# A change to a kernel

A Trainium2 kernel in raw Bass. Each change is traced through the code before it is run; then its result is given, and at the end why.

## The inputs

From the reference program:

~~~python
D_MODEL = 1024
BATCH = 1
SEQ = 256
DEPTH = 2
N_A_LAYERS = DEPTH // 2
N_B_LAYERS = DEPTH - N_A_LAYERS
N_DENSE = (DEPTH + 1) // 2
N_MOE = DEPTH // 2
HEAD_DIM = 64
N_HEADS = D_MODEL // HEAD_DIM
LORA_DECAY = 64
LORA_ICLR = 64
LORA_VRES = 32
LORA_GATE = 160
GN_EPS = 64e-5
LN_EPS = 1e-5
MOBA_BLOCK = 256
MOBA_TOPK = 3
QUERY_CHUNK = 64
D_FF = 2816
N_EXPERTS = 8
TOP_K_EXPERTS = 2
D_FF_EXPERT = 3584
DEEPNORM_ALPHA = (2.0 * DEPTH) ** 0.25
DEEPNORM_BETA = (8.0 * DEPTH) ** -0.25
GRID_W = 64
CTX_LEN = 256
EPS = 1e-6
NEG_INF = -1e30
NA_HEADS = 8
NA_HEAD_DIM = 64
NA_WIN_ROWS = 8
NA_WIN_COLS = 16
NA_WIDTH = NA_HEADS * NA_HEAD_DIM
ML_HEADS = 4
ML_HEAD_DIM = 128
ML_WIDTH = ML_HEADS * ML_HEAD_DIM
ML_CHUNK = 128
ML_CONV = 3
ML_GATES = 4 * ML_HEADS
EVEN_IN = 3 * NA_WIDTH + 4 * ML_WIDTH + ML_GATES
EVEN_OUT = NA_WIDTH + ML_WIDTH
MLA_HEADS = 16
MLA_NOPE = 64
MLA_ROPE = 32
MLA_V = 64
MLA_QK_DIM = MLA_NOPE + MLA_ROPE
MLA_Q_RANK = 256
MLA_KV_RANK = 128
def setup_inputs(seed=0):
    out = dict(first_inputs(seed))
    for name, value in second_inputs(seed + 1).items():
        if name != "x":
            out[name + "_2"] = value
    return out
def setup_inputs(seed=0):
    import zlib
    import numpy as np
    out = dict(_drawn_inputs(seed))
    spreads = {}
    factors = {'rwkv_decay_w1': 8.0,
     'rwkv_decay_w2': 8.0,
     'rwkv_iclr_a0': 5.005,
     'rwkv_iclr_a1': 4.636,
     'rwkv_iclr_a2': 4.84,
     'rwkv_k_k': 4.723,
     'rwkv_k_a': 4.995,
     'rwkv_gn_g': 4.918,
     'rwkv_gn_b': 8.0,
     'ffn_conv_b_2': 4.297,
     'ev_conv_b_2': 8.0,
     'ev_rpb_2': 8.0,
     'od_q_norm_g_2': 8.0,
     'od_kv_norm_g_2': 3.126}
    for name, (base, spread) in spreads.items():
        noise = np.random.default_rng([zlib.crc32(name.encode()), seed]).standard_normal(out[name].shape)
        drawn = base * np.exp(spread * noise) if base else spread * noise
        out[name] = jnp.asarray(drawn.astype(out[name].dtype))
    for name, factor in factors.items():
        out[name] = (out[name] * factor).astype(out[name].dtype)
    return out
~~~

## The kernel

This version passes the check below. Parts that the changes do not touch are left out, as marked.

~~~python
import math
from contextlib import ExitStack
import concourse.bass as bass
from concourse import mybir
F32 = mybir.dt.float32
U32 = mybir.dt.uint32
F32R = mybir.dt.float32r
ALU = mybir.AluOpType
ACT = mybir.ActivationFunctionType
AX = mybir.AxisListType.X
P = 128
D = 1024
KT = D // P
T = 256
# ... lines 15 to 25 left out
    def up(self, by=1):
        self.n += by
        return self.h, by
    def at(self, k):
        return self.h, self.base + k
    def now(self):
        return self.h, self.n
class Kern:
    def __init__(self, nc, ctx, ins, out):
# ... lines 35 to 40 left out
        self.dve, self.act, self.pool = Sig(sem("dve_chain")), Sig(sem("act_chain")), Sig(sem("pool_chain"))
        self.free_sigs = [Sig(sem(f"signal{n}")) for n in range(14)]
        self.load = Sig(sem("small_loads"))
        self.dense_gated, self.dense_hid, self.dense_added, self.dense_flipped, self.dense_turned = (
            Sig(sem(f"dense_{n}")) for n in ("gated", "hidden", "added", "flipped", "turned"))
# ... lines 46 to 67 left out
        self.ps = [ctx.enter_context(nc.psum_tensor(f"bank{b}", [P, 512], F32)) for b in range(8)]
        self.plan, self.taken, self.issued, self.later = [], 0, 0, []
        self.ident = sb("ident", [P, P])
        self.ones = sb("ones", [P, P])
# ... lines 72 to 154 left out
    def __init__(self, K, st, chunks, depth, rows=None, over=None, bufs=None):
        self.K, self.first, self.rows = K, K.taken, rows and (*rows, 0, None)[0:4] if rows and len(rows) == 2 else rows
# ... lines 157 to 168 left out
    def at(self, c, i):
        return c % self.depth * 2 + i
    def act_half(self, act):
        K = self.K
# ... lines 173 to 189 left out
        K = self.K
# ... lines 191 to 203 left out
def linear_cols(K, jobs, zero=None, late=None):
# ... lines 205 to 257 left out
    bank = lambda c, h: K.ps[c % 3 * 2 + h][:, :]
# ... lines 259 to 309 left out
def mm_rows(K, pe, x, kts, first=True, final=True, banks=(0, 1, 2, 3), tts=TT):
# ... lines 311 to 326 left out
    for tt in range(tts):
# ... lines 328 to 331 left out
def linear_rows(K, x, kts, evac, tts=TT, after=None, sqrts=None, root_bufs=(), depth=2, loads=(), tail=None):
# ... lines 333 to 336 left out
        K.tile = K.free_sigs[10]
        K.tile.base = K.tile.n
# ... lines 339 to 398 left out
def to_cols(K, rows, cols, tiles, tts=TT, evac=None, width=P, zero=None):
# ... lines 400 to 454 left out
def gated_ffn(K, x, hid, chunks, over, tail, conv=None, late=None, base=0):
# ... lines 456 to 469 left out
        K.tile = K.free_sigs[10]
        K.tile.base = K.tile.n
# ... lines 472 to 611 left out
def rwkv_front(K, units, cols, bones, hsel, bonus, dstate, edge, loads):
    nc, i = K.nc, K.i
    V, A = nc.vector, nc.scalar
    S = K.front
# ... lines 616 to 628 left out
    def up(ins, name):
        return ins.then_inc(S[name].h, 1)
    def at(name, n):
        return S[name].h, n
    with ExitStack() as st:
# ... lines 634 to 648 left out
        with K.begin() as block:
            @block.tensor
            def _(pe):
# ... lines 652 to 664 left out
                pe.wait_ge(*at("mixed", 1))
                low_rank(0, w1s, mix_w, 0, 64)
                pe.wait_ge(*at("mixed", 2))
                low_rank(1, a1s, mix_a, 0, 64)
                pe.wait_ge(*at("mixed", 3))
# ... lines 670 to 692 left out
                pe.wait_ge(*at("mixed", 4))
# ... lines 694 to 696 left out
                pe.wait_ge(*at("mixed", 5))
# ... lines 698 to 708 left out
                pe.wait_ge(*at("mixed", 6))
# ... lines 710 to 727 left out
            def _(act):
# ... lines 729 to 745 left out
                for j in range(KT):
                    last = A.activation(kmod[:, j, :], aT[:, j, :], ACT.Identity, bias=omk[:, j:j + 1],
                                        scale=k_a[:, j:j + 1])
# ... lines 749 to 752 left out
                act.wait_ge(*at("mixed", 6))
# ... lines 754 to 785 left out
            def _(dve):
# ... lines 787 to 825 left out
                dve.wait_ge(*at("grown", 1))
# ... lines 827 to 843 left out
def rwkv(K, h1, turned):
    nc, i = K.nc, K.i
    with ExitStack() as st:
        S = lambda *s: scratch(K, st, *s)
        units, = S([P, 14, CH])
        unit = lambda n, pat="p (j t) -> p j t", **kw: units[:, n, :].rearrange(pat, **kw)
        cols, = S([P, 5, KT])
# ... lines 851 to 863 left out
        yT, xr = unit(2, j=KT), unit(3, j=TT)
        to_cols(K, lambda tt, j: yr[:, tt, j * P:(j + 1) * P], lambda j, tt: yT[:, j, tt * P:(tt + 1) * P], KT)
        project_post_norm(K, st, yT, range(KT), xr, h1, 0, turned, 3, depth=1, loads=[(xr, i["x_rows"])])
class Modulation:
    def __init__(self, K, pairs, before, mod, bank=4):
        self.K, self.first, self.pairs, self.before, self.mod, self.bank = K, K.paired, pairs, before, mod, bank
# ... lines 870 to 874 left out
        K, nc, mod = self.K, self.K.nc, self.mod
# ... lines 876 to 893 left out
        K = self.K
# ... lines 895 to 899 left out
        K = self.K
# ... lines 901 to 904 left out
def norm_rows(K, st, rows, n, more=()):
    V = K.nc.vector
    g, b = scratch(K, st, [P, D], [P, D])
    K.later = [(g[:, :], K.i["ln_g"][n].partition_broadcast(P)), (b[:, :], K.i["ln_b"][n].partition_broadcast(P)), *more]
    def step(dve, m):
        if m == 0:
            dve.wait_ge(*K.load.at(16 * (2 + len(more))))
        tt = m % TT
        K.v(dve, V.tensor_tensor(rows[:, tt, :], rows[:, tt, :], (g if m < TT else b)[:, :], ALU.mult if m < TT else ALU.add))
    return step
def post_norm(K, st, chunks, x, out, n, cols, pairs, loads=(), base=0):
    nc, i = K.nc, K.i
    V = nc.vector
    S = K.passing
# ... lines 919 to 924 left out
    def tail(_, done, room=None):
        extra = Modulation(K, pairs, chunks, mod, 4 - base)
        bank = lambda tt, q: K.ps[base + 2 * tt + q]
        spare = K.ps[7 - base]
        def tensor(pe):
# ... lines 930 to 938 left out
            nc.tensor.transpose(spare[:, 0:2 * KT], lines[:, :], K.ident[0:2 * KT, 0:2 * KT]).then_inc(*gained.up())
# ... lines 940 to 972 left out
        def vector(dve):
# ... lines 974 to 985 left out
            def scale(tt):
# ... lines 987 to 1004 left out
def project_post_norm(K, st, hT, kts, x, out, n, cols, pairs, depth=2, loads=()):
    tail, loads = post_norm(K, st, len(kts) // 2, x, out, n, cols, pairs, loads)
    linear_rows(K, hT, kts, None, depth=depth, loads=loads, tail=tail)
def wkv(K, AR, Bt, Kt, vr, G0, G1, G2, G3, Dm, DTs, Wm, tri, level, Brow, Krow, Sbd, dstate, bones, yr, gr, bonus, gg, gb, small):
    nc = K.nc
    V = nc.vector
    S = K.wkv
    XV, SV = AR[:, :, 0, 0, :], AR[:, :, 0, 1, :]
    G = (G0, G1, G2, G3)
    def up(ins, name):
        return ins.then_inc(S[name].h, 1)
# ... lines 1016 to 1023 left out
    with K.begin() as block:
# ... lines 1025 to 1202 left out
        def _(dve):
            def norm(tt, n):
                mean, var = small[:, 0, :], small[:, 1, :]
                y = yr[:, tt, :].rearrange("p (h e) -> p h e", h=16)
                sq = Brow[:, :].rearrange("p (h e) -> p h e", h=16)
                by_head = lambda a: bc(a.unsqueeze(2), [P, 16, 64])
                t = vr[:, 0, :]
                if n == 0:
                    K.v(dve, V.reduce_sum(mean, y, AX))
                    K.v(dve, V.tensor_scalar(mean, mean, 1.0 / 64, None, ALU.mult))
                elif n == 1:
                    K.v(dve, V.tensor_tensor(y, y, by_head(mean), ALU.subtract))
                elif n == 2:
                    K.v(dve, V.tensor_tensor(sq, y, y, ALU.mult))
                elif n == 3:
                    K.v(dve, V.reduce_sum(var, sq, AX))
                    up(V.tensor_scalar(var, var, 1.0 / 64, 64e-5, ALU.mult, ALU.add), "norm_ask")
                elif n == 4:
                    dve.wait_ge(S["norm_root"].h, tt + 1)
                    K.v(dve, V.reciprocal(var, var))
                    K.v(dve, V.tensor_tensor(y, y, by_head(var), ALU.mult))
                elif n == 5:
                    K.v(dve, V.tensor_tensor(yr[:, tt, :], yr[:, tt, :], gg, ALU.mult))
                elif n == 6:
                    K.v(dve, V.tensor_tensor(yr[:, tt, :], yr[:, tt, :], t, ALU.add))
                    K.v(dve, V.tensor_tensor(yr[:, tt, :], yr[:, tt, :], gr[:, tt, :], ALU.mult))
                elif n == 7:
                    dve.wait_ge(S["norm_loaded"].h, 32)
                    K.v(dve, V.tensor_tensor(t.rearrange("p (h e) -> p h e", h=16),
                                             vr[:, tt, :].rearrange("p (h e) -> p h e", h=16),
                                             by_head(bonus[:, tt, :]), ALU.mult))
                else:
                    K.v(dve, V.tensor_tensor(t, t, gb, ALU.add))
# ... lines 1236 to 1340 left out
def attention(K, st, units, outs, room=None):
    nc = K.nc
    V = nc.vector
    N, NG = len(units), len(outs)
# ... lines 1345 to 1348 left out
    scored, ready, expd, turned, copied, applied, divided, flipped, landed = K.sig(9)
    end = lambda u: u - 6 >= 0 and (u - 6) % 8 == 7 and (u - 6) // 8 < NG
    flip_at = lambda u: u - 8 >= 0 and (u - 8) % 8 == 7 and (u - 8) // 8 < NG
    with K.begin() as block:
        @block.tensor
        def _(pe):
# ... lines 1355 to 1381 left out
            def flip(g):
                pe.wait_ge(*divided.at(g + 1))
                if g:
                    pe.wait_ge(*landed.at(g))
                for m in range(4):
                    last = nc.tensor.transpose(K.ps[7][:, m * P:(m + 1) * P], heads[:, g % 2, m * P:(m + 1) * P],
                                               K.ident[:, :])
                last.then_inc(*flipped.up())
# ... lines 1390 to 1399 left out
        def _(dve):
# ... lines 1401 to 1405 left out
            def divide(g):
                dve.wait_ge(*applied.at(8 * g + 8))
                if g >= 2:
                    dve.wait_ge(*flipped.at(g - 1))
                s = total[:, 8 * g:8 * g + 8]
                K.v(dve, V.reciprocal(s, s))
                V.tensor_tensor(heads[:, g % 2, :].rearrange("p (h e) -> p h e", h=8),
                                K.ps[5 + g % 2][:, :].rearrange("p (h e) -> p h e", h=8),
                                bc(s.unsqueeze(2), [P, 8, 64]), ALU.mult).then_inc(*divided.up())
# ... lines 1415 to 1423 left out
        def _(act):
            for u in range(N + 9):
# ... lines 1426 to 1431 left out
                if flip_at(u):
                    g = (u - 8) // 8
                    act.wait_ge(*flipped.at(g + 1))
# ... lines 1435 to 1456 left out
        bank = lambda c, h: K.ps[c % 3][:, h * T:(h + 1) * T]
# ... lines 1458 to 1537 left out
def causal_attention(K, hT, h2, h3, turned, loads):
    i = K.i
    with ExitStack() as st:
# ... lines 1541 to 1544 left out
        one, low = (st.enter_context(K.nc.sbuf_tensor(f"s{K.uniq}_{n}", [P, P], F32R)) for n in ("one", "causal"))
# ... lines 1546 to 1562 left out
        project_post_norm(K, st, oT, range(KT), h2, h3, 2, turned, 3, loads=loads)
CAP = 96
# ... lines 1565 to 1567 left out
WIDE = FE // 512
# ... lines 1569 to 1580 left out
def moe(K, hT, h3, h4, tables, lines, y_at):
    nc, i = K.nc, K.i
    V = nc.vector
    with ExitStack() as st:
        acc = h4
        rt, low, tri, iota = tables
        S = K.routed
# ... lines 1588 to 1598 left out
        with K.begin() as block:
            @block.tensor
            def _(pe):
# ... lines 1602 to 1610 left out
                nc.tensor.matmul(K.ps[1][:, NE:2 * NE], K.ones[:, :], rank[:, 0, :], start=True, stop=False)
                nc.tensor.matmul(K.ps[1][:, NE:2 * NE], tri[:, :], rank[:, 1, :], start=False, stop=True)
                nc.tensor.matmul(K.ps[1][:, 2 * NE:3 * NE], K.ones[:, :], rank[:, 0, :], start=True, stop=False)
                nc.tensor.matmul(K.ps[1][:, 2 * NE:3 * NE], K.ones[:, :], rank[:, 1, :], start=False, stop=True)\
# ... lines 1615 to 1677 left out
        with K.begin() as block:
# ... lines 1679 to 1700 left out
            def _(sp):
                first = K.taken
                def fill(e, n):
                    sp.wait_ge(K.used.h, e * PER + (first + n + 1))
                    row = ROWS[(n + R) % PER] + (n + R) // PER * PER
                    sp.dma_start(K.ring[:, (first + n) % R, :], i["moe_w"][e * PER + row] if isinstance(e, int) else
                                 i["moe_w"][bass.ds(e * PER + row, 1)].rearrange("o p c -> p (o c)"))\
# ... lines 1708 to 1717 left out
def dense_experts(K, hT, acc, gates, st, u0):
    nc = K.nc
    V = nc.vector
    sg, hrow, hidT = scratch(K, st, [P, TT, 512], [P, TT, 512], [P, 4, T])
    gated, hready, added, tready, turned = K.dense_gated, K.dense_hid, K.dense_added, K.dense_flipped, K.dense_turned
    def tensor(pe):
        first, wave = K.taken, PER // R
        with pe.Fori(0, NE) as e:
# ... lines 1726 to 1750 left out
            for s in range(WIDE):
# ... lines 1752 to 1757 left out
                for q in range(4):
                    for tt in range(TT):
                        last = nc.tensor.transpose(K.ps[4 + q // 2][:, (q % 2 * TT + tt) * P:(q % 2 * TT + tt + 1) * P],
                                                   hrow[:, tt, q * P:(q + 1) * P], K.ident[:, :])
# ... lines 1762 to 1777 left out
    def vector(dve):
        with dve.Fori(0, NE) as e:
            for s in range(WIDE):
# ... lines 1781 to 1783 left out
                for tt in range(TT):
                    last = V.tensor_tensor(hrow[:, tt, :], sg[:, tt, :], K.ps[6 + tt][:, :], ALU.mult)
                last.then_inc(hready.h, 1)
            dve.wait_ge(K.used.h, e * PER + (u0 + PER))
            for tt in range(TT):
                for h in range(2):
                    a = acc[:, tt, h * 512:(h + 1) * 512]
                    last = V.scalar_tensor_tensor(a, K.ps[tt * 2 + h][:, :], gates[:, tt, bass.ds(e, 1)], a,
# ... lines 1792 to 1795 left out
def routed_experts(K, hT, h3, acc, gates, slot, iota, st, first, y_at):
# ... lines 1797 to 1800 left out
    sg, hrow = (hT[0:CAP, 4 * n:4 * n + 4, :].rearrange("p k t -> p (k t)").rearrange("p (b n) -> p b n", b=2) for n in range(2))
# ... lines 1802 to 1811 left out
    S = K.routed
    N = len(PAIRS)
# ... lines 1814 to 1816 left out
    gate, up, flip = K.ps[0][0:CAP, :], K.ps[1][0:CAP, :], K.ps[4][:, 0:4 * CAP]
# ... lines 1818 to 1825 left out
    def gather(pe, e):
# ... lines 1827 to 1829 left out
        for tt in range(TT):
            nc.tensor.transpose(K.ps[7][0:CAP, tt * P:(tt + 1) * P], pick[:, tt, :], K.ident[:, :])
# ... lines 1832 to 1837 left out
    def tensor(pe):
# ... lines 1839 to 1849 left out
        def flips(e, s):
# ... lines 1851 to 1853 left out
            for q in range(4):
                last = nc.tensor.transpose(K.ps[4][:, q * CAP:(q + 1) * CAP],
                                           hrow[:, (e * WIDE + s) % 2, q * P:(q + 1) * P], K.ident[0:CAP, 0:CAP])
            last.then_inc(S["flipped"].h, 1)
        for e in range(NE):
            for p, (kind, s) in enumerate(PAIRS):
                n, step = e * N + p, e * WIDE + s
                b = n % DEEP
                if kind == "d":
                    pe.wait_ge(S["low"].h, step + 1)
                    if s == 0 and e:
                        pe.wait_ge(S["kept_low"].h, e)
                    for i in range(2):
                        pe.wait_ge(K.used.h, u0 + 2 * n + i + 1)
                        for q in range(2):
                            k = 2 * i + q
                            for h in range(2):
                                c = slice(k * D + h * 512, k * D + (h + 1) * 512)
                                for m, (xs, ws) in enumerate(((tlo, whi), (thi, wlo), (thi, whi))):
                                    last = nc.tensor.matmul(K.ps[2 + h][0:CAP, :], xs[:, step % 2, k, :], ws[:, b, c],
# ... lines 1874 to 1877 left out
                else:
                    o, read = (gate, "gated") if kind == "g" else (up, "hidden")
                    if step:
                        pe.wait_ge(S[read].h, step)
# ... lines 1882 to 1913 left out
    def scalar(act):
        def after(n):
            e, p = divmod(n, N)
            kind, s = PAIRS[p]
            step = e * WIDE + s
            act.wait_ge(S["done"].h, n + 1)
            if kind == "g":
                if step >= 2:
                    act.wait_ge(S["hidden"].h, step - 1)
                nc.scalar.activation(sg[:, step % 2, :], gate, ACT.Silu).then_inc(S["gated"].h, 1)
# ... lines 1924 to 1929 left out
        def turned(n):
# ... lines 1931 to 1933 left out
            if (kind == "d" and s < WIDE - 1) or (kind, s) == ("g", 1):
                step = e * WIDE + t
                act.wait_ge(S["flipped"].h, step + 1)
                if step >= 2:
                    e2, t2 = divmod(step - 2, WIDE)
                    act.wait_ge(S["done"].h, e2 * N + AT["d", t2] + 1)
                nc.scalar.activation(thi[:, step % 2, :, :].rearrange("p q s -> p (q s)"), flip, ACT.Copy)\
# ... lines 1941 to 1960 left out
        for tt in range(TT):
# ... lines 1962 to 1969 left out
    def vector(dve):
        def after(n):
            e, p = divmod(n, N)
            kind, s = PAIRS[p]
            step = e * WIDE + s
            if kind == "u":
                dve.wait_ge(S["done"].h, n + 1)
                dve.wait_ge(S["gated"].h, step + 1)
                if step >= 2:
                    dve.wait_ge(S["flipped"].h, step - 1)
                V.tensor_tensor(hrow[:, step % 2, :], sg[:, step % 2, :], up, ALU.mult).then_inc(S["hidden"].h, 1)
# ... lines 1981 to 1986 left out
        def turned(n):
# ... lines 1988 to 1990 left out
            if (kind == "d" and s < WIDE - 1) or (kind, s) == ("g", 1):
                step = e * WIDE + t
                dve.wait_ge(S["turned"].h, step + 1)
                V.tensor_tensor(tlo[:, step % 2, :, :].rearrange("p q s -> p (q s)"), flip,
                                thi[:, step % 2, :, :].rearrange("p q s -> p (q s)"), ALU.subtract)\
# ... lines 1996 to 2034 left out
def adaln(K, x4, coef, grow, hT, loads):
    nc, i = K.nc, K.i
    V = nc.vector
    S = K.begun
    for s in S.values():
        s.base = s.n
    (tokens, gains, norm_ask, norm_root, normed, squared, summed, rooted, ready, turned, placed, gates_made, row_made,
     row_kept, cols_in, biases, kept, placed_low) = (
        S[n] for n in ("tokens", "gains", "norm_ask", "norm_root", "normed", "squared", "summed", "rooted", "ready", "turned",
                       "placed", "gates_made", "row_made", "row_kept", "cols_in", "biases", "kept", "placed_low"))
    at = lambda l, kind: K.columns[:, 6 * l + (KIND.index(kind) if l else kind)]
    ORDER = (2, 3, 0, 1)
    ab, ng = scratch(K, K.ctx, [P, 2, 4, KT], [P, 2, 4, KT])
    with ExitStack() as st:
# ... lines 2049 to 2053 left out
        bank = lambda n, q: K.ps[2 * (n % 2) + q]
# ... lines 2055 to 2062 left out
        with K.begin() as block:
            @block.tensor
            def _(pe):
# ... lines 2066 to 2076 left out
                def row(hr):
# ... lines 2078 to 2081 left out
                    for m in range(4):
                        last = nc.tensor.matmul(K.ps[7][:, m * P:(m + 1) * P],
                                                bc(gcol[:, hr // 2, hr % 2 * 4 + m:hr % 2 * 4 + m + 1], [P, P]),
                                                K.ident[:, :], start=True, stop=True)
                    last.then_inc(*row_made.up())
                pe.wait_ge(*cols_in.at(48))
                nc.tensor.matmul(K.ps[7][:, 0:4 * KT], lines[:, :], K.ident[0:4 * KT, 0:4 * KT], start=True, stop=True)\
# ... lines 2089 to 2115 left out
            def _(dve):
# ... lines 2117 to 2127 left out
                def diagonals(a):
# ... lines 2129 to 2131 left out
                    for tt in range(a, a + 2):
                        V.tensor_scalar(diag[:, tt, :], K.ident[:, :], root[:, tt:tt + 1], None, ALU.mult)\
# ... lines 2134 to 2160 left out
                for tt in range(TT):
# ... lines 2162 to 2164 left out
                    K.v(dve, V.tensor_tensor(z, z, b_[:, :], ALU.add), normed)
# ... lines 2166 to 2174 left out
            def _(act):
                def square(tt):
                    act.wait_ge(*(normed.at(tt + 1) if tt < TT else tokens.at(16)))
# ... lines 2178 to 2189 left out
                def place(n):
                    tt = ORDER[n]
                    act.wait_ge(*turned.at(2 * n + 1))
                    for j in range(4):
                        last = nc.scalar.activation(hT[:, j, tt * P:(tt + 1) * P], bank(n, 0)[:, j * P:(j + 1) * P],
                                                    ACT.Identity, bias=coef[:, 0, 0, tt // TT, 1, j:j + 1],
                                                    scale=coef[:, 0, 0, tt // TT, 0, j:j + 1])
# ... lines 2197 to 2244 left out
def passage(K, st, done, x, tts, gates, nxt, room, base=0):
    nc = K.nc
    V = nc.vector
    S = K.passing
# ... lines 2249 to 2253 left out
    junk, scaled = room
# ... lines 2255 to 2258 left out
        for tt in range(tts):
# ... lines 2260 to 2266 left out
    def scalar(act):
# ... lines 2268 to 2283 left out
        def place(tt):
            act.wait_ge(*turned.at(2 * tt + 1))
            for j in range(4):
                last = nc.scalar.activation(hT[:, j, tt * P:(tt + 1) * P], K.ps[base + 2 * tt][:, j * P:(j + 1) * P], ACT.Identity,
                                            bias=coef[:, tt // TT, 1, j:j + 1], scale=coef[:, tt // TT, 0, j:j + 1])
# ... lines 2289 to 2311 left out
    def vector(dve):
# ... lines 2313 to 2318 left out
        for s in range(tts + (2 if nxt else 0)):
            if 0 < s < tts - 1:
                total(s + 1)
            if s < tts:
# ... lines 2323 to 2325 left out
                for h in range(2):
                    c = slice(h * 512, h * 512 + 512)
                    last = V.scalar_tensor_tensor(scaled[:, c], K.ps[base + 2 * s + h][:, :], r, gates[s // TT][:, c],
# ... lines 2329 to 2336 left out
            if s < tts:
                K.v(dve, V.tensor_tensor(x[:, s, :], x[:, s, :], scaled[:, 0:D], ALU.add), renewed)
            if nxt and 0 <= s - 1 < tts:
# ... lines 2340 to 2343 left out
                K.v(dve, V.tensor_scalar(diag[:, (s - 1) % 2, :], K.ident[:, :], r2, None, ALU.mult), ready)
# ... lines 2345 to 2352 left out
def conv_ffn(K, x, tts, hT, conv, gates, grow_at, nxt=None):
# ... lines 2354 to 2360 left out
def even_layer(K, late, x4, hT, gates, nxt):
    nc, i = K.nc, K.i
    V = nc.vector
    with ExitStack() as st:
# ... lines 2365 to 2369 left out
        yT = two(0)
# ... lines 2371 to 2378 left out
        K.later = [(cw[:, :, :], i["ev_conv_w"]), (cb[:, :], i["ev_conv_b"]), (gw[:, :, :], i["ev_w_gates"]),
                    (gb[:, :], i["ev_gate_b"].partition_broadcast(P)), (tri[:, :, :], i["ml_tri"]),
                    (mask[:, :, :], i["ml_mask"])]
        keep = lambda dst, f=1.0: lambda act, c, h, o: nc.scalar.activation(dst[:, 2 * c + h, :], o, ACT.Copy, scale=f)
# ... lines 2383 to 2386 left out
        K.later = [(b5[64 * (qr % 2):64 * (qr % 2) + 64, h, qr // 2, :, :],
                    i["rpb"][h, 7 - qr:11 - qr, :, :].rearrange("r q k -> q r k")) for qr in range(4) for h in range(8)]
# ... lines 2389 to 2394 left out
        neighbourhood(K, naq, nak, nav, bias, yT, (hT[:, 0:4, :], hT[:, 4:8, :]))
        hrow = one(3)
        mlstm(K, raw, mlv, mlo, hrow, yT, hT, naq, units, u8, args, peak, mask, SEQ)
        inner.close()
        linear_rows(K, yT, range(KT), None, tts=4, depth=1, tail=lambda s, done: passage(
            K, s, done, x4, 4, gates, nxt, (one(2, t=512)[:, 0:2, :], units[:, 3, 0:D])))
def mlstm_gates(K, hT, outs, raw, spare, bias, window, gate, conv, tri, G8, lf, tmp, bb, tot, u8, args, m_st, peak, SEQ):
# ... lines 2402 to 2404 left out
    S = K.gating
# ... lines 2406 to 2408 left out
        S[n] for n in ("gated", "asked", "given", "summed", "u_made", "u_turned", "peaked", "peaks_back", "args_made",
                       "tapped", "active", "rows_kept", "m_made", "m_turned"))
# ... lines 2411 to 2414 left out
    order = (4, 5, 6, 7, 0, 1, 2, 3)
    flat = lambda a: a.rearrange("p d k h -> p (d k h)")
    with K.begin() as block:
        @block.tensor
        def _(pe):
# ... lines 2420 to 2425 left out
            for m in range(3):
                if m:
                    pe.wait_ge(*kept.at(m))
                for c in range(2):
# ... lines 2430 to 2435 left out
                    if (m, c) == (0, 1):
# ... lines 2437 to 2440 left out
                        nc.tensor.matmul(K.ps[6][:, 32:64], K.ones[:, :], flat(lf), start=True, stop=True)\
                            .then_inc(*summed.up())
                    if (m, c) == (1, 0):
                        pe.wait_ge(*u_made.at(1))
                        for d in range(2):
                            last = nc.tensor.transpose(K.ps[5][0:16, d * P:(d + 1) * P],
                                                       u8[:, d, :, :].rearrange("p k h -> p (k h)"), K.ident[:, :])
                        last.then_inc(*u_turned.up())
                    if (m, c) == (2, 0):
                        pe.wait_ge(*peaked.at(1))
                        for d in range(2):
                            nc.tensor.transpose(K.ps[4][:, 16 * d:16 * d + 16], run[1][:, d, data[d]], K.ident[0:16, 0:16])
                            last = nc.tensor.matmul(K.ps[4][:, 32 + 16 * d:48 + 16 * d], K.ones[0:16, :], diag[:, d, :],
                                                    start=True, stop=True)
                        last.then_inc(*peaks_back.up())
                    if (m, c) == (2, 1):
                        pe.wait_ge(*m_made.at(1))
                        for d in range(2):
                            last = nc.tensor.matmul(K.ps[5][0:16, d:d + 1], m_st[0:1, d, :, :].rearrange("p k h -> p (k h)"),
                                                    K.ones[0:1, 0:1], start=True, stop=True)
                        last.then_inc(*m_turned.up())
        @block.vector
        def _(dve):
            def tap(n):
                j, t = order[n], taps[n % 2]
# ... lines 2466 to 2511 left out
            for d in range(2):
                c = 191 if d == 0 else 0
                last = V.tensor_scalar(diag[:, d, :], K.ident[0:16, 0:16], run[1][:, d, c:c + 1], None, ALU.mult)
# ... lines 2515 to 2540 left out
        def _(act):
# ... lines 2542 to 2546 left out
            def silu(n):
                act.wait_ge(*tapped.at(n + 1))
                K.a(act, nc.scalar.activation(raw[:, order[n], :], taps[n % 2], ACT.Silu), active)
# ... lines 2550 to 2556 left out
            K.a(act, nc.scalar.activation(raw[:, 0:4, :], raw[:, 0:4, :], ACT.Copy, scale=P ** -0.5))
# ... lines 2558 to 2565 left out
def neighbourhood(K, q, k, v, bias, yT, room):
    units, outs = [], []
    for tt in range(4):
        keys = range(tt // 2 * 2, 4)
        for h in range(8):
            units.append((q[:, h, tt * P:(tt + 1) * P], k[:, h // 2, keys[0] * P:T2], [v[:, b, h * 64:(h + 1) * 64] for b in keys],
                          None if tt >= TT else (K.ident[:, :], bias[:, 2 * h + tt, :], 0)))
        outs.append(yT[:, 0:4, tt * P:(tt + 1) * P])
    with ExitStack() as st:
        attention(K, st, units, outs, room)
def mlstm(K, cqk, vrow, gate, hrow, yT, hT, naq, units, u8, args, peak, mask, SEQ):
    nc = K.nc
    V = nc.vector
    S = K.scan
    for s in S.values():
        s.base = s.n
    broad, weights, scored, keyed, added, grown, weighted, summed, scaled, mixed, read, ask, rooted, normed, flipped, placed = (
        S[n] for n in ("broad", "weights", "scored", "keyed", "added", "grown", "weighted", "summed", "scaled",
                       "mixed", "read", "norm_ask", "norm_root", "normed", "flipped", "placed"))
    gain_in, turned = S["gain_in"], S["turned"]
    flat = lambda a: a.rearrange("p j t -> p (j t)")
    W = flat(hT).rearrange("p (i d h t) -> p i d h t", i=4, d=2, h=4)
    Kw = flat(naq)[:, 0:24 * P].rearrange("p (k d h e) -> p k d h e", k=3, d=2, h=4)
    grid = lambda a: a.rearrange("p (d h e) -> p d h e", d=2, h=4)
    C = (grid(units[:, 1, 0:8 * P]), grid(units[:, 1, 8 * P:16 * P]), grid(flat(naq)[:, 24 * P:32 * P]))
    slot = lambda k, d: 0 if k == 1 else 1 if (k == 3) == (d == 0) else 2
    other = units[:, 4, 0:1024].rearrange("p (b n) -> p b n", b=2)
    small = units[:, 2, :]
    mg = small[:, 0:512]
    ns = small[:, 512:544].rearrange("p (k d h) -> p k d h", k=4, d=2)
    den, neg, far = (small[:, n:n + 8].rearrange("p (d h) -> p d h", d=2) for n in (544, 552, 560))
    st = small[:, 576:600].rearrange("p (h s) -> p h s", h=4)
    mv = small[:, 600:632].rearrange("p (i h s) -> p i h s", i=4, h=4)
# ... lines 2599 to 2604 stand in the diff
    head = lambda h: slice(h * P, (h + 1) * P)
    with K.begin() as block:
        @block.tensor
        def _(pe):
            def row(i):
                for d in range(2):
                    if i:
                        pe.wait_ge(*weights.at(2 * i + d - 1))
                    nc.tensor.matmul(K.ps[d][:, :].rearrange("p (h t) -> p h t", h=4), K.ident[:, :],
                                     bc(mask[:, 1 - d, :].unsqueeze(1), [P, 4, P]), start=True, stop=False)
                    for h in range(4):
                        r = 4 * step[i][d] + h
                        last = nc.tensor.matmul(K.ps[d][:, head(h)], bc(K.ident[:, r:r + 1], [P, P]), peak[:, d, :],
                                                start=False, stop=h == 3)
                    last.then_inc(*broad.up())
            def score(i):
                pe.wait_ge(*(weighted.at(i) if i else keyed.at(3)))
                for h in range(4):
                    last = nc.tensor.matmul(K.ps[2][:, head(h)], cqk[:, 4 + h, cols(order[i])], cqk[:, h, cols(order[i])],
                                            start=True, stop=True)
                last.then_inc(*scored.up())
            def turn(tt):
                for h in range(4):
                    last = nc.tensor.transpose(K.ps[home[tt]][:, head(h)], cqk[:, 4 + h, cols(tt)], K.ident[:, :])
                last.then_inc(*turned.up())
            def grow(k):
                pe.wait_ge(*keyed.at(2 if k == 1 else k + 1))
                if k == 2:
                    pe.wait_ge(*grown.at(1))
                for d in range(2):
                    for h in range(4):
                        last = nc.tensor.matmul(K.ps[3 + 2 * (k % 2) + d][:, head(h)], Kw[:, k, d, h, :],
                                                vrow[:, SEQ[d][k], head(h)], start=True, stop=True)
                last.then_inc(*added.up())
            def total():
                pe.wait_ge(*keyed.at(3))
                for n in range(24):
                    last = nc.tensor.matmul(K.ps[7][:, n:n + 1], Kw[:, n // 8, n // 4 % 2, n % 4, :], K.ones[:, 0:1],
                                            start=True, stop=True)
                last.then_inc(*added.up())
# ... lines 2645 to 2657 stand in the diff
                a, b = ds[0], ds[-1] + 1
                for h in range(4):
                    c = slot(step[i][a], a)
                    at = h % 2 * 256
                    nc.tensor.matmul(K.ps[5 + h // 2][:, at + a * P:at + b * P], cqk[:, h, cols(tt)], C[c][:, a:b, h, :],
                                     start=True, stop=True)
                    last = nc.tensor.matmul(K.ps[7][:, o + 8 + 2 * h + a:o + 8 + 2 * h + b], cqk[:, h, cols(tt)],
                                            ns[:, c, a:b, h], start=True, stop=True)
                last.then_inc(*summed.up())
            for tt in (2, 3, 0, 1):
                turn(tt)
            row(0)
            grow(0)
            grow(1)
            total()
            score(0)
            row(1)
            grow(2)
# ... lines 2676 to 2690 stand in the diff
                dve.wait_ge(*weights.at(2 * i + 2))
                dve.wait_ge(*scored.at(i + 1))
                kq = K.ps[2][:, :].rearrange("p (h t) -> p h t", h=4)
                for d in range(2):
                    last = V.tensor_tensor(W[:, i, d], kq, W[:, i, d], ALU.mult)
                K.v(dve, last, weighted)
            def state(k):
                for d in range(2):
                    for h in range(4):
                        src = K.ps[3 + 2 * ((k - 1) % 2) + d][:, head(h)]
# ... lines 2701 to 2707 stand in the diff
                past = K.ps[7][:, o + 8:o + 16].rearrange("p (h d) -> p d h", d=2)
                ds = [d for d in range(2) if step[i][d]]
                for d in ds:
                    last = V.tensor_tensor(neg[:, d], past[:, d], later[:, d, step[i][d], :], ALU.mult)
                K.v(dve, last)
                for d in range(2):
                    last = (V.tensor_tensor(den[:, d], own[:, d], neg[:, d], ALU.add) if d in ds else
                            V.tensor_copy(den[:, d], own[:, d]))
                K.v(dve, last)
                K.v(dve, V.tensor_scalar(neg, den, -1.0, None, ALU.mult))
                K.v(dve, V.tensor_tensor(den, den, neg, ALU.max))
                for d in range(2):
                    last = V.tensor_tensor(den[:, d], den[:, d], never[:, d, step[i][d], :], ALU.max)
                K.v(dve, last)
                K.v(dve, V.reciprocal(den, den), scaled)
# ... lines 2723 to 2728 stand in the diff
                    for h in range(4):
                        at = h % 2 * 256 + d * P
                        to = z[h] if d == 0 else other[:, i % 2, head(h)]
                        last = V.scalar_tensor_tensor(to, K.ps[5 + h // 2][:, at:at + P], far[:, d, h:h + 1], to,
                                                      ALU.mult, ALU.add)
                K.v(dve, last, read)
                K.v(dve, V.tensor_tensor(hrow[:, tt, :], hrow[:, tt, :], other[:, i % 2, :], ALU.add))
                K.v(dve, V.tensor_tensor(hrow[:, tt, :], hrow[:, tt, :], gate[:, tt, :], ALU.mult))
                for h in range(4):
                    last = V.bn_stats(st[:, h, :], z[h])
                K.v(dve, last)
                for h in range(4):
                    last = V.bn_aggr(mv[:, i, h, :], st[:, h, :])
                K.v(dve, last)
                K.v(dve, V.tensor_scalar(rs[:, i, :], mv[:, i, :, 1], EPS, None, ALU.add), ask)
            def norm(i):
                dve.wait_ge(*rooted.at(i + 1))
                K.v(dve, V.reciprocal(rs[:, i, :], rs[:, i, :]))
                dve.wait_ge(*gain_in.at(16))
                for h in range(4):
                    z = hrow[:, order[i], head(h)]
                    last = V.tensor_scalar(z, z, mv[:, i, h, 0:1], rs[:, i, h:h + 1], ALU.subtract, ALU.mult)
                K.v(dve, last)
                K.v(dve, V.tensor_tensor(hrow[:, order[i], :], hrow[:, order[i], :], mg, ALU.mult), normed)
# ... lines 2753 to 2761 left out
            K.v(dve, last, grown)
            weigh(0)
            dve.wait_ge(*added.at(2))
            state(2)
            dve.wait_ge(*added.at(3))
            sums = lambda k: K.ps[7][:, 8 * k:8 * k + 8].rearrange("p (d h) -> p d h", d=2)
            K.v(dve, V.tensor_copy(ns[:, 0], sums(0)))
            for k in range(1, 3):
                for d in range(2):
                    a, b = slot(k, d), slot(k + 1, d)
                    K.v(dve, V.tensor_tensor(ns[:, b, d], ns[:, a, d], decay[:, d, k, :], ALU.mult))
                    K.v(dve, V.tensor_tensor(ns[:, b, d], ns[:, b, d], sums(k)[:, d], ALU.add))
# ... lines 2774 to 2784 stand in the diff
                for d in range(2):
                    act.wait_ge(*broad.at(2 * i + d + 1))
                    for h in range(4):
                        last = nc.scalar.activation(W[:, i, d, h, :], K.ps[d][:, head(h)], ACT.Exp,
                                                    bias=u8[:, d, step[i][d], h:h + 1])
                    last.then_inc(*weights.up())
            for i in range(4):
                weight(i)
            for i in range(4):
                act.wait_ge(*scaled.at(i + 1))
# ... lines 2795 to 2807 stand in the diff
        def _(sp):
            sp.dma_start(mg, K.i["ev_ml_norm_g"].partition_broadcast(P)).then_inc(*gain_in.up(16))
            K.stream(sp)
def latent(K, st, hT, wkv, wq, ups, ckvT, cqT, kT, qT, vr, H, QK):
    nc, i = K.nc, K.i
    V = nc.vector
    S = K.latent
    for s in S.values():
        s.base = s.n
    (first_in, table_in, up_in, kv_made, q_made, squared, ask, rooted, copied, spun, kv_diag, q_diag, kv_turned, kv_kept,
     rope_turned, q_turned, q_kept, wide, wide_kept, key, key_kept, value, value_kept, turned, flipped, landed, landed_v) = (
        S[n] for n in (
            "first_in", "table_in", "up_in", "kv_made", "q_made", "squared", "ask", "rooted", "copied", "spun", "kv_diag",
            "q_diag", "kv_turned", "kv_kept", "rope_turned", "q_turned", "q_kept", "wide", "wide_kept", "key", "key_kept",
            "value", "value_kept", "turned", "flipped", "landed", "landed_v"))
# ... lines 2823 to 2833 left out
    cols = lambda tt: slice(tt * P, (tt + 1) * P)
    with K.begin() as block:
        @block.tensor
        def _(pe):
# ... lines 2838 to 2843 left out
            def queries(tt):
                for b in range(3):
                    for k in range(2):
                        last = nc.tensor.matmul(K.ps[b][:, :], cqT[:, k, cols(tt)], wuq[:, k, b * 512:(b + 1) * 512],
                                                start=(k == 0), stop=(k == 1))
                    last.then_inc(*wide.up())
            def values(n):
                pe.wait_ge(*(wide_kept.at(6) if n < 4 else value_kept.at(n - 3)))
                tt, b = divmod(n, 2)
                nc.tensor.matmul(K.ps[value_bank(n)][:, :], ckvT[:, cols(tt)], wuv[:, b * 512:(b + 1) * 512],
                                 start=True, stop=True).then_inc(*value.up())
            pe.wait_ge(*K.load.now())
            for tt in range(4):
                for k in range(KT):
                    last = nc.tensor.matmul(kvs(tt), hT[:, k, cols(tt)], wkv[:, k, :], start=(k == 0), stop=(k == KT - 1))
                last.then_inc(*kv_made.up())
            pe.wait_ge(*first_in.at(16))
            for tt in range(TT):
                for k in range(KT):
                    last = nc.tensor.matmul(qs(tt), hT[:, k, cols(tt)], wq[:, k, :], start=(k == 0), stop=(k == KT - 1))
                last.then_inc(*q_made.up())
            pe.wait_ge(*kv_diag.at(1))
            for tt in range(4):
                last = nc.tensor.matmul(K.ps[4][:, cols(tt)], ckv[:, tt, 0:P], kdiag[:, tt, :], start=True, stop=True)
            last.then_inc(*kv_turned.up())
            pe.wait_ge(*spun.at(1))
            for tt in range(4):
                last = nc.tensor.transpose(K.ps[5][0:32, cols(tt)], ckv[:, tt, P:160], K.ident[:, :])
# ... lines 2872 to 2895 left out
            for n in range(8):
# ... lines 2897 to 2901 left out
                for j in range(4):
                    last = nc.tensor.transpose(K.ps[n][0:QK, cols(j)], qr[:, tt, (j0 + j) * QK:(j0 + j + 1) * QK],
                                               K.ident[:, :])
                last.then_inc(*flipped.up())
        @block.vector
        def _(dve):
# ... lines 2908 to 2927 left out
            for tt in range(4):
                last = V.tensor_scalar(kdiag[:, tt, :], K.ident[:, :], rt[:, tt:tt + 1], None, ALU.mult)
# ... lines 2930 to 2938 left out
            for tt in range(TT):
                last = V.tensor_scalar(diag[:, tt, :], K.ident[:, :], rt[:, 4 + tt:5 + tt], None, ALU.mult)
# ... lines 2941 to 2951 left out
            for n in range(1, 8, 2):
                dve.wait_ge(*flipped.at(n + 1))
                K.v(dve, V.tensor_scalar(qT[0:QK, n % 4 * 4:n % 4 * 4 + 4, cols(n // 4)],
# ... lines 2955 to 2957 left out
        def _(act):
# ... lines 2959 to 2962 left out
            for tt in range(4):
                act.wait_ge(*copied.at(tt + 1))
                nc.scalar.activation(kT[:, 14, cols(tt)], ckv[:, tt, 0:P], ACT.Square, accum_out=rt[:, tt:tt + 1])\
# ... lines 2966 to 2974 left out
            nc.scalar.activation(ckvT[:, :], K.ps[4][:, :], ACT.Copy, scale=g[:, 2:3]).then_inc(*kv_kept.up())
# ... lines 2976 to 2979 left out
            for j in range(2):
                last = nc.scalar.activation(cqT[:, j, :], K.ps[3][:, j * T:(j + 1) * T], ACT.Copy, scale=g[:, j:j + 1])
# ... lines 2982 to 2984 left out
            for tt in range(4):
                last = nc.scalar.activation(kT[64:96, :, cols(tt)], bc(K.ps[5][0:32, cols(tt)].unsqueeze(1), [32, H, P]),
                                            ACT.Copy)
            last.then_inc(*landed.up())
            for n in range(0, 8, 2):
                act.wait_ge(*flipped.at(n + 1))
                nc.scalar.activation(qT[0:QK, n % 4 * 4:n % 4 * 4 + 4, cols(n // 4)],
                                     K.ps[n][0:QK, :].rearrange("p (j t) -> p j t", j=4), ACT.Copy, scale=QK ** -0.5)\
# ... lines 2993 to 3025 left out
        linear_rows(K, oT, range(KT), None, depth=1, tail=lambda s, done: passage(K, s, done, x4, TT, gates, nxt, room))
def second_stack(K, x4):
    over = [*K.scan.values(), *K.gating.values()]
    K.latent = dict(zip((
        "first_in", "table_in", "up_in", "kv_made", "q_made", "squared", "ask", "rooted", "copied", "spun", "kv_diag",
        "q_diag", "kv_turned", "kv_kept", "rope_turned", "q_turned", "q_kept", "wide", "wide_kept", "key", "key_kept",
        "value", "value_kept", "turned", "flipped", "landed", "landed_v"), over))
# ... lines 3033 to 3042 left out
    K.later = [(wkv[:, :, :], K.i["od_w_dkv"])]
# ... lines 3044 to 3055 left out
        K = Kern(nc, ctx, i, out)
# ... lines 3057 to 3134 left out
def lay_out(np, a):
# ... lines 3136 to 3156 left out
    order = [("g", 0), ("u", 0)]
    for c in range(1, STEPS):
        order += [("g", c), ("u", c), ("d", c - 1)]
    order.append(("d", STEPS - 1))
    moe = np.empty((NE, PER, P, CH), np.float32)
    for e in range(NE):
        side = {"g": by_cols(np, a["moe_w_gate"][0, e]), "u": by_cols(np, a["moe_w_up"][0, e]),
                "d": by_rows(np, a["moe_w_down"][0, e])}
        for n, (kind, c) in enumerate(order):
# ... lines 3166 to 3208 left out
~~~

## The check

Each version is built for the chip and then run in the instruction-level simulator with its race detector on. The run must end, and the outputs must be finite and agree with the reference within bounds. A version can fail by a data race, a semaphore race, a deadlock, NaN or inf, wrong values, a read of memory that it has not written, or a refusal by the build. The simulator fills memory that was never written with NaN and refuses most reads of bytes that still belong to an earlier tile. The race detector takes semaphore waits and drains, with what follows from them, as order. Queue order serves between TensorE's matmuls and transposes, except in the row-tile case below; on another engine it does not order a compute instruction's write after an earlier compute instruction's read, whatever the distance. It also counts as data races, when nothing orders them, two engines on one PSUM bank and 32-partition quadrant, reads included; two matmuls from different row tiles of one tiling mode into one bank and quadrant; and two Pool instructions in which different Q7 cores both read or both write the same 16 partitions, the cores being counted from each operand's start partition. A wait on an engine's compute instruction covers its earlier compute instructions. Most reads of SBUF or PSUM bytes last written under another tensor's name are refused, padding included.

## Change 1, to the kernel above

~~~diff
--- before.py
+++ after.py
@@ -2599,6 +2599,8 @@
     rs = small[:, 632:648].rearrange("p (i h) -> p i h", i=4)
     order = (2, 3, 1, 0)
     home = (2, 7, 5, 6)
+    own_bank = lambda i, d: (0 if i % 2 else 3) + d
+    flip_bank = (2, 3, 4, 0)
     step = [[SEQ[d].index(tt) for d in range(2)] for tt in order]
     later, never, decay, write = (args[:, n] for n in range(4))
     cols = lambda tt: slice(tt * P, (tt + 1) * P)
@@ -2645,13 +2647,17 @@
             def apply(i):
                 tt, o = order[i], 32 + 16 * i
                 pe.wait_ge(*weighted.at(i + 1))
-                pe.wait_ge(*(mixed.at(i) if i else grown.at(3)))
+                pe.wait_ge(*(grown.at(3) if i == 0 else weights.at(8) if i == 1 else mixed.at(i - 1)))
                 for d in range(2):
                     for h in range(4):
-                        nc.tensor.matmul(K.ps[3 + d][:, head(h)], W[:, i, d, h, :], vrow[:, tt, head(h)],
+                        nc.tensor.matmul(K.ps[own_bank(i, d)][:, head(h)], W[:, i, d, h, :], vrow[:, tt, head(h)],
                                          start=True, stop=True)
                         nc.tensor.matmul(K.ps[7][:, o + 4 * d + h:o + 4 * d + h + 1], W[:, i, d, h, :],
                                          K.ones[:, 0:1], start=True, stop=True)
+                if i == 3:
+                    flip(0)
+                    pe.wait_ge(*mixed.at(3))
+                    flip(1)
                 if i:
                     pe.wait_ge(*read.at(i))
                 ds = [d for d in range(2) if step[i][d]]
@@ -2676,15 +2682,17 @@
             score(1)
             row(2)
             row(3)
+            def flip(i):
+                pe.wait_ge(*normed.at(i + 1))
+                for h in range(4):
+                    last = nc.tensor.transpose(K.ps[flip_bank[i]][:, head(h)], hrow[:, order[i], head(h)], K.ident[:, :])
+                last.then_inc(*flipped.up())
             for i in range(4):
                 apply(i)
                 if i + 2 < 4:
                     score(i + 2)
-            for i in range(4):
-                pe.wait_ge(*normed.at(i + 1))
-                for h in range(4):
-                    last = nc.tensor.transpose(K.ps[i][:, head(h)], hrow[:, order[i], head(h)], K.ident[:, :])
-                last.then_inc(*flipped.up())
+            flip(2)
+            flip(3)
         @block.vector
         def _(dve):
             def weigh(i):
@@ -2701,7 +2709,7 @@
                         last = V.scalar_tensor_tensor(C[slot(k, d)][:, d, h, :], C[slot(k - 1, d)][:, d, h, :], decay[:, d, k - 1, h:h + 1], src,
                                                       ALU.mult, ALU.add)
                 K.v(dve, last, grown)
-            def mix(i):
+            def divide(i):
                 tt, o = order[i], 32 + 16 * i
                 dve.wait_ge(*summed.at(i + 1))
                 own = K.ps[7][:, o:o + 8].rearrange("p (d h) -> p d h", d=2)
@@ -2723,6 +2731,8 @@
                 for d in ds:
                     last = V.tensor_tensor(far[:, d], den[:, d], later[:, d, step[i][d], :], ALU.mult)
                 K.v(dve, last)
+            def mix(i):
+                tt, ds = order[i], [d for d in range(2) if step[i][d]]
                 dve.wait_ge(*mixed.at(i + 1))
                 z = [hrow[:, tt, head(h)] for h in range(4)]
                 for d in ds:
@@ -2774,11 +2784,16 @@
             dve.wait_ge(*added.at(4))
             state(3)
             weigh(1)
-            for i in range(4):
+            divide(0)
+            weigh(2)
+            mix(0)
+            for i in range(1, 4):
+                divide(i)
+                norm(i - 1)
+                if i == 1:
+                    weigh(3)
                 mix(i)
-                if i + 2 < 4:
-                    weigh(i + 2)
-                norm(i)
+            norm(3)
         @block.scalar
         def _(act):
             def weight(i):
@@ -2795,13 +2810,14 @@
                 for d in range(2):
                     for h in range(4):
                         to = hrow[:, order[i], head(h)] if d == 0 else other[:, i % 2, head(h)]
-                        last = nc.scalar.activation(to, K.ps[3 + d][:, head(h)], ACT.Copy, scale=den[:, d, h:h + 1])
+                        last = nc.scalar.activation(to, K.ps[own_bank(i, d)][:, head(h)], ACT.Copy, scale=den[:, d, h:h + 1])
                 last.then_inc(*mixed.up())
                 act.wait_ge(*ask.at(i + 1))
                 nc.scalar.activation(rs[:, i, :], rs[:, i, :], ACT.Sqrt).then_inc(*rooted.up())
             for i in range(4):
                 act.wait_ge(*flipped.at(i + 1))
-                nc.scalar.activation(yT[:, 4:8, cols(order[i])], K.ps[i][:, :].rearrange("p (h t) -> p h t", h=4), ACT.Copy)\
+                nc.scalar.activation(yT[:, 4:8, cols(order[i])],
+                                     K.ps[flip_bank[i]][:, :].rearrange("p (h t) -> p h t", h=4), ACT.Copy)\
                     .then_inc(*placed.up())
             act.wait_ge(*placed.now())
         @block.sync
~~~

### Trace

1. The hunks, in order.
 - New tables: `own_bank(i, d)` gives banks 3,4 for even i and 0,1 for odd i; `flip_bank = (2, 3, 4, 0)`.
 - `apply(i)`: the guard `mixed.at(i)` becomes `grown.at(3)`, `weights.at(8)`, `mixed.at(1)`, `mixed.at(2)` for i = 0..3. Its product bank changes; flips 0 and 1 move inside apply(3). The column sums in `K.ps[7]` at `o = 32 + 16 * i` stay.
 - `flip` becomes a function; flips 2 and 3 come last.
 - `mix` is split into `divide` (bank 7, `den`, `neg`, `far`) and `mix` (banks 5, 6, `hrow`, `other`).
 - The vector order becomes weigh 1, divide 0, weigh 2, mix 0, divide 1, norm 0, weigh 3, mix 1, divide 2, norm 1, mix 2, divide 3, norm 2, mix 3, norm 3.
 - Scalar reads `own_bank` and `flip_bank`.

2. Product banks. Are banks 0,1 free for apply(1)? `row` fills them and `weight(i)` reads them, the last read being the eighth `weights` increment. apply(1) waits `weights.at(8)`. For apply(2), banks 3,4 were read by scalar trip 0, which ends in `mixed` 1, and that is the wait. For apply(3), banks 0,1 were read by trip 1, ending in `mixed` 2, also waited. apply(0) waits `grown.at(3)`, after state(3) has read its source banks. The product banks are ordered.

3. Flip banks. Bank 2: scores 0..3 are read by weigh 0..3, and apply(3) has waited `weighted.at(4)` before flip(0). Bank 3 for flip(1): the last reader is scalar trip 2, and `pe.wait_ge(*mixed.at(3))` covers it. Bank 4 for flip(2) is under the same wait. Bank 0 for flip(3): `normed.at(4)` follows mix(3), which waits `mixed.at(4)`, so trip 3's reads are over. Scalar reads each bank only after `flipped.at(i + 1)`. Each closes.

4. Can the new order lock? divide(0) needs `summed` 1 from apply(0). weigh(2) needs `scored` 3; score(2) is issued before apply(1) and needs only `weighted` 2, from weigh(1). mix(0) needs `mixed` 1, available after `scaled` 1, and gives `read` 1, which the second half of apply(1) needs. divide(1) gets `summed` 2. norm(0) needs `rooted` 1, fed by `ask` from mix(0). weigh(3) needs `scored` 4, and score(3) follows apply(1). mix(1) gives `read` 2 for apply(2). In apply(3), flip(0) needs norm(0), flip(1) needs norm(1), and norm(1) follows divide(2), which needs only `summed` 3. mix(2) then gives `read` 3. No cycle appears.

5. Scratch reuse. Does divide(1) overwrite `den` while scalar still reads it as a scale? mix(0) has already waited `mixed` 1, which covers those reads. `far` is read by mix(i) before divide(i + 1) on the vector chain, through `K.v(dve, last, read)`. `other[:, i % 2]` for trip 2 is rewritten only after `scaled` 3, which comes after mix(0). The body of `K.v` is left out; it is a vector-engine helper and the placement of these calls is what matters here.

6. Bank 7. apply(i) also writes it before its `read` wait:
 `nc.tensor.matmul(K.ps[7][:, o + 4 * d + h:o + 4 * d + h + 1], W[:, i, d, h, :],`
 divide(i) reads it:
 `own = K.ps[7][:, o:o + 8]` and `past = K.ps[7][:, o + 8:o + 16]`.
 Are divide(i - 1)'s reads finished before apply(i)'s sums start? In the old code `mixed.at(i)` closed this: trip i - 1 on scalar waits `scaled.at(i)`, which follows the vector reads of bank 7. That route must be looked for again, since the new guard asks for less.

7. First trip: apply(0) writes columns 32 to 39 and its past columns of bank 7, then raises `summed` to 1. divide(0) waits for it and starts its copy or add of columns 32 to 39. Meanwhile TensorE does score(2), whose only wait is `weighted.at(2)`. That increment comes from weigh(1), before divide(0). Then apply(1) waits `weighted.at(2)`, already met, and `weights.at(8)`, raised by scalar's weight(3). Scalar runs all four weights before its first `scaled` wait, so `weights` 8 carries nothing about divide(0). Its matmuls then write bank 7 columns 48 to 55 over all 128 partitions. The later `read.at(1)` would order divide(0), but it stands after these writes.

8. Do disjoint columns save it? The Trainium skill's PSUM page says that a TensorE write and a VectorE read on one bank and 32-partition quadrant collide even at different columns, and that the bank must be guarded by semaphores. Here bank 7 is 2 KiB and columns 32 to 55 all lie in it. Both accesses cover the same quadrants. The pair is therefore unordered and conflicting.

9. Middle and last trips. apply(2) waits `weighted.at(3)` (weigh(2), before divide(1)) and `mixed.at(1)`; the preceding score(3) waits only `weighted.at(3)`. divide(1)'s reads of bank 7 columns 48 to 63 are unordered against writes at 64 to 71. apply(3) waits `weighted.at(4)` (weigh(3), before divide(2)) and `mixed.at(2)`, so divide(2)'s reads are exposed to columns 80 to 87. Flips 0 and 1 come after those sums and do not help. The fault repeats on three trips.

10. The `sums(k)` reads of bank 7 precede state(3), hence `grown` 3, which apply(0) waits. Banks 5 and 6 remain behind `read.at(i)`. These close.

11. Weighing. Values, space and progress look sound on the printed lines. The missing order between divide(i - 1) and the bank 7 sums of apply(i) holds for every schedule as seen by a detector that uses waits. The first pair met would be divide(0) against apply(1). The forecast is a data race in the form of a PSUM bank conflict.

Verdict before the run: it fails with a data race (chance of passing: 4 in 100).

### Result

The version failed with a data race.

~~~text
PsumBankConflict: PSUM bank conflict (core 0): DVE READ(bank7) and the earlier PE WRITE(bank7) both use PSUM bank 7, partitions 0-31, and nothing orders them: the earlier instruction is PE instruction #9324 and engine DVE is only synchronized with PE instructions through #9316.
Prior Instruction I-18462 :  PE Matmult out=[dt.float32@bank7_set+49:[[512, 128], [1, 1]]] in=[dt.float32@ones_set:[[128, 128], [1, 1]], dt.float32@s35_1_set+1152:[[4096, 128], [1, 128]]] start_tensor_calc=True stop_tensor_calc=True tile_size=(128, 128) tile_position=(0, 0) 
Current Instruction I-18632 : DVE TensorTensor wait:S[scan_summed]>=1 out=[dt.float32@s41_0_set+4652:[[18432, 128], [1, 4]]] in=[dt.float32@bank7_set+41:[[512, 128], [2, 4]], dt.float32@s48_0_set+20:[[192, 128], [1, 4]]] op=AluOpType.mult  update:S[dve_chain]++1
~~~

## Trying a fix

Steps 7 to 9 found this: the PE write at `bank7_set+49` is apply(1)'s sum for d = 0, h = 1; the DVE read at +41, step 2, behind `scan_summed` 1 is divide(0)'s `past[:, 1]`. PE #9324 lies beyond #9316, so `scaled.at(i)` must precede the sums.

~~~diff
--- before.py
+++ after.py
@@ -2653,4 +2653,8 @@
                         nc.tensor.matmul(K.ps[own_bank(i, d)][:, head(h)], W[:, i, d, h, :], vrow[:, tt, head(h)],
                                          start=True, stop=True)
+                if i:
+                    pe.wait_ge(*scaled.at(i))
+                for d in range(2):
+                    for h in range(4):
                         nc.tensor.matmul(K.ps[7][:, o + 4 * d + h:o + 4 * d + h + 1], W[:, i, d, h, :],
                                          K.ones[:, 0:1], start=True, stop=True)
~~~

`scaled` i comes from divide(i - 1)'s reciprocal, after every bank 7 read of that trip, so it orders those reads before the sums of apply(i) for i = 1 to 3. divide(i - 1) needs only `summed` i and earlier mixes, all fed by earlier TensorE work, so no cycle forms. The products keep their early start in the alternating banks. The remaining risk is a second race in the reordered schedule or in lines left out. Chance of passing: 90 in 100.

The patched version passed the check.

The run confirms that one wait before the sums ends the reported conflict and shows no second fault; the patched version was not run on a chip. The patch cures the fault. It gives up the overlap of those sums with `divide(i - 1)` and the product-and-sum pairing. The forecast's "needs only `summed` i and earlier mixes" is false: on the vector queue `divide(2)` also follows `norm(0)` and `weigh(3)`, behind `rooted` 1 and `scored` 4.

## Why change 1 failed

The deciding rule, from the Trainium skill's PSUM page, is per bank and 32-partition quadrant, whatever the columns. Before the change `mixed.at(i)` protected these lines, since scalar raises it only after `scaled.at(i)`. That page measured TensorE writes against VectorE reads raising an error on trn2, with colliding readers mostly getting wrong data. A chip is harmed whenever the two overlap; this version was not run on one.

The trace in hindsight. The forecast was right. Steps 6 to 8 decided it: the lost route through `mixed.at(i)`, the guards of apply(1), and the bank rule.

Step 7 has divide(0) start with "its copy or add of columns 32 to 39": `divide` first multiplies `past[:, d]` by `later`, and the message shows columns 41, 43, 45 and 47. The copy or add of `own` comes after.

The pair in step 11, "divide(0) against apply(1)", is the one reported. Step 9's later trips follow from the printed waits, but the run stopped at the first, and the patched version guards all three with the same wait. Step 5 leaned on the left-out body of `K.v`. The patch rests on it too, since `scaled` is raised through `K.v(dve, V.reciprocal(den, den), scaled)`. The pass of the patched version supports steps 2 to 4 on product banks, flip banks and progress in the simulator.

To carry over. When a wait is replaced by an earlier one so that a product can move to another PSUM bank, list every other bank written after that wait and find what orders each with its last reader; disjoint columns of one bank do not count.
